# A change to a kernel

A Trainium2 kernel in raw Bass. Each change is traced through the code before it is run; then its result is given, and at the end why.

## The inputs

From the reference program:

~~~python
D_MODEL = 1024
BATCH = 1
SEQ = 1024
DEPTH = 2
CTX_LEN = 256
GRID_W = 64
WIN_HEADS = 8
WIN_KV_HEADS = 2
WIN_GROUP = WIN_HEADS // WIN_KV_HEADS
WIN_HEAD_DIM = 64
WINDOW = 128
BAND_BLOCK = 128
MLA_HEADS = 8
MLA_Q_RANK = 384
MLA_KV_RANK = 256
MLA_NOPE_DIM = 64
MLA_ROPE_DIM = 32
MLA_V_DIM = 64
QUERY_BLOCK = 128
N_EXPERTS = 16
CAPACITY_FACTOR = 2
EXPERT_FF = 1024
ROPE_THETA = 10000.0
LN_EPS = 1e-5
RMS_EPS = 1e-6
NEG_INF = -1e30
ALPHA = (2 * DEPTH) ** 0.25
BETA = (8 * DEPTH) ** -0.25
N_BRANCH = 2
WIN_Q_W = WIN_HEADS * WIN_HEAD_DIM
WIN_KV_W = WIN_KV_HEADS * WIN_HEAD_DIM
MLA_OUT_W = MLA_HEADS * MLA_V_DIM
WIN_SCALE = WIN_HEAD_DIM ** -0.5
MLA_SCALE = (MLA_NOPE_DIM + MLA_ROPE_DIM) ** -0.5
KEY_SIZES = [WIN_KV_W, WIN_KV_W, MLA_KV_RANK, MLA_ROPE_DIM]
QUERY_SIZES = [WIN_Q_W, MLA_Q_RANK, N_BRANCH * D_MODEL]
KEY_COLS = sum(KEY_SIZES)
IN_COLS = KEY_COLS + sum(QUERY_SIZES)
kernel_name = "hybrid_dit_gqa_mla_ecmoe"
_drawn_inputs = setup_inputs
def setup_inputs(seed: int = 0) -> dict:
    key = jax.random.key(seed)
    ks = jax.random.split(key, 24)
    f32 = jnp.float32
    L, D = DEPTH, D_MODEL
    def nrm(k, shape, scale):
        return jax.random.normal(k, shape, f32) * scale
    def gain(k, shape):
        return 1.0 + 0.02 * jax.random.normal(k, shape, f32)
    return {
        "x": nrm(ks[0], (BATCH, SEQ, D), 1.0),
        "c": nrm(ks[1], (BATCH, D), 1.0),
        "ctx": nrm(ks[2], (BATCH, CTX_LEN, D), 1.0),
        "c_ctx": nrm(ks[3], (D,), 1.0),
        "w_ada": nrm(ks[4], (L, D, 6 * D), 0.5 * D ** -0.5),
        "b_ada": nrm(ks[5], (L, 6 * D), 0.02),
        "w_in": nrm(ks[6], (L, D, IN_COLS), D ** -0.5),
        "attn_sink": nrm(ks[7], (L, WIN_HEADS), 0.5),
        "mla_q_norm": gain(ks[8], (L, MLA_Q_RANK)),
        "mla_kv_norm": gain(ks[9], (L, MLA_KV_RANK)),
        "w_uq": nrm(ks[10], (L, MLA_Q_RANK, MLA_HEADS * (MLA_NOPE_DIM + MLA_ROPE_DIM)), MLA_Q_RANK ** -0.5),
        "w_ukv": nrm(ks[11], (L, MLA_KV_RANK, MLA_HEADS * (MLA_NOPE_DIM + MLA_V_DIM)), MLA_KV_RANK ** -0.5),
        "w_oa": nrm(ks[12], (L, WIN_Q_W, D), WIN_Q_W ** -0.5),
        "w_ob": nrm(ks[13], (L, MLA_OUT_W, D), MLA_OUT_W ** -0.5),
        "w_out": nrm(ks[14], (L, D, D), BETA * D ** -0.5),
        "ln1_g": gain(ks[15], (L, D)),
        "ln1_b": nrm(ks[16], (L, D), 0.02),
        "w_router": nrm(ks[17], (L, D, N_EXPERTS), D ** -0.5),
        "w_exp_gate": nrm(ks[18], (L, N_EXPERTS, D, EXPERT_FF), D ** -0.5),
        "w_exp_up": nrm(ks[19], (L, N_EXPERTS, D, EXPERT_FF), D ** -0.5),
        "w_exp_down": nrm(ks[20], (L, N_EXPERTS, EXPERT_FF, D), BETA * EXPERT_FF ** -0.5),
        "ln2_g": gain(ks[21], (L, D)),
        "ln2_b": nrm(ks[22], (L, D), 0.02),
    }
def setup_inputs(seed=0):
    import zlib
    import numpy as np
    out = dict(_drawn_inputs(seed))
    spreads = {}
    factors = {'ctx': 8.0,
     'c_ctx': 4.205,
     'b_ada': 8.0,
     'attn_sink': 64.0,
     'mla_q_norm': 8.0,
     'mla_kv_norm': 8.0,
     'w_uq': 8.0,
     'w_oa': 2.807,
     'w_ob': 2.815}
    for name, (base, spread) in spreads.items():
        noise = np.random.default_rng([zlib.crc32(name.encode()), seed]).standard_normal(out[name].shape)
        drawn = base * np.exp(spread * noise) if base else spread * noise
        out[name] = __import__('jax').numpy.asarray(drawn.astype(out[name].dtype))
    for name, factor in factors.items():
        out[name] = (out[name] * factor).astype(out[name].dtype)
    return out
~~~

## The kernel

This version passes the check below. Parts that the changes do not touch are left out, as marked.

~~~python
from contextlib import ExitStack
import concourse.bass as bass
import numpy as np
from concourse import mybir
F32 = mybir.dt.float32
U32 = mybir.dt.uint32
ALU = mybir.AluOpType
ACT = mybir.ActivationFunctionType
AX = mybir.AxisListType
P = 128
D = 1024
KD = D // P
CTX, SEQ = 256, 1024
TOK = CTX + SEQ
TC, TT = CTX // P, TOK // P
DEPTH = 2
GRID_W = 64
WH, WKV, WD = 8, 2, 64
MH, NOPE, ROPE, MV = 8, 64, 32, 64
QR, KVR = 384, 256
MQ = NOPE + ROPE
# ... lines 22 to 26 left out
WSCALE = float(WD ** -0.5)
MSCALE = float(MQ ** -0.5)
C_KA, C_CKV, C_KR, C_QA, C_CQ, C_G = 0, 256, 512, 544, 1056, 1440
def ds(i, n):
    return slice(i, i + n) if isinstance(i, int) else bass.ds(i, n)
class Sems:
    def __init__(self, sems, before=None):
        self.sems, self.before = sems, before or {}
# ... lines 35 to 63 left out
def build(nc, a, out):
    with ExitStack() as ctx:
# ... lines 66 to 76 left out
        PS = ctx.enter_context(nc.psum_tensor("PS", [P, 8, 512], F32))
# ... lines 78 to 87 left out
        gcol = at(336, DEPTH, 5)
        epsc = at(346, 2)
        sinks = at(352, DEPTH, 2, WH)
        stat = at(384, 96)
        ones1 = at(480, 2)
        R = 512
# ... lines 94 to 111 left out
        w_uq = at(R + 11520, 3, MH * MQ)
# ... lines 113 to 115 left out
        rW = at(R + 17920, 10, WD)
        rC = at(R + 18560, 10, WD)
        latn = at(R + 19200, KVR + QR)
        latTt = at(R + 19840, 5, P)
        ksb = at(R + 20480, MH, MQ)
        qsb = at(R + 21248, MH, MQ)
        qWs = at(R + 22016, 4, P)
        qMs = at(R + 22528, MH, P)
        tmpm = at(R + 23552, 4, ROPE)
        junk = at(R + 23680, QR)
# ... lines 126 to 129 left out
        kaT = at(O + 15360, TOK + P)
# ... lines 131 to 134 left out
        PM = at(R + 10240, 2, 1280)
        PT = at(R + 12800, 40, P)
        PW = at(R + 17920, 1280)
# ... lines 138 to 240 left out
        def x_rows(l, t):
            if l:
                return xs_d[ds(t * P, P), :]
            if isinstance(t, int) and t < TC:
                return a["ctx"][0, t * P:(t + 1) * P, :]
            return a["x"][0, ds((t - TC) * P, P), :]
        def tiles(eng, body, first=0):
            for t in range(first, TC):
                body(t, t, False)
            with eng.Fori(TC, TT - 1) as t:
                body(t, t, False)
# ... lines 252 to 257 stand in the diff
        def led_pairs(l, eng, lead, body):
            lead(0, None if l == 0 else 0)
            if l == 0:
                body(0, 0, None, 0)
            for i in range(3):
                body(i + 1 - l, TC + i * 2, i, i + 1)
            body(4 - l, TC + 6, 3, None)
# ... lines 265 to 321 left out
        def _(sp):
            def ld(dst, src, sem):
                sp.dma_start(dst, src).then_inc(sem, 16)
# ... lines 325 to 331 left out
            def constants():
                for l in range(DEPTH):
                    with nc.allow_non_contiguous_dma(reason="five short columns"):
                        ld(gcol[:, l, 0:2], a["mla_kv_norm"][l].rearrange("(k p) -> p k", p=P), G["const_in"])
                        ld(gcol[:, l, 2:5], a["mla_q_norm"][l].rearrange("(k p) -> p k", p=P), G["const_in"])
                    ld(sinks[:, l, 0, :], a["attn_sink"][l:l + 1, :].to_broadcast([P, WH]), G["const_in"])
            def proj_weights(l):
                w = a["w_in"][l].rearrange("(k p) n -> p k n", p=P)
                parts = [(2, w_p1, w[:, :, C_KA:C_KR], "wp_in"),
# ... lines 341 to 344 left out
                         (8, w_uq, a["w_uq"][l].rearrange("(k p) n -> p k n", p=P), "wu_in")]
                return parts
            def tables(l):
                ld(tabs, a["rope"].rearrange("(t p) n -> p t n", p=P), L[l]["tab_in"])
            def ada_load(l, c, buf, u):
                cols = ds(c * 512, 512)
                ld(buf, a["w_ada"][l].rearrange("(k p) n -> p k n", p=P)[:, :, cols], G[f"ada_in{u}"])
                ld(adb[0:1, u, :], a["b_ada"][l:l + 1, cols], G[f"ada_in{u}"])
            def ada_store(l, c, u):
                sp.wait_ge(G["rowc"], c + (9 if l else -3))
                sp.nop(nofuse=True)
                for v in range(2):
                    ld(mod_d[l, ds(v * 48 + c * 4, 4), :], adr[v:P:32, u, :], G[f"mod_st{u}"])
            for l in range(DEPTH):
                s = L[l]
                for free, dst, src, sem in proj_weights(l):
                    if l:
                        sp.wait_ge(*L[l - 1]("au", 8 * (E - 1) + free))
                    ld(dst, src, s[sem])
# ... lines 364 to 367 left out
                def keep_x(t):
                    sp.wait_ge(*L[0]("g2", t + 1))
                    ld(xs_d[ds(t * P, P), :], xb, L[0]["out_st"])
                if l:
                    keep_x(0)
                def q_tile(t0, u):
                    ld(qMt[0:MQ, u].rearrange("p a b -> p (a b)"), qM_d[ds(t0 + u, 1)].rearrange("o p n -> (o p) n"), s[f"q_in{u}"])
                    ld(qWt[:, u].rearrange("p a b -> p (a b)"), qW_d[ds(t0 + u, 1)].rearrange("o p n -> (o p) n"), s[f"q_in{u}"])
                def step(t, n, last):
# ... lines 377 to 384 stand in the diff
                            ld(mask[:, u, P:], a["wmask"], s["m_in"])
                            ld(mask[:, u, 0:P], a["wmask"][:, 512:640], s["m_in"])
                    sp.wait_ge(*s("h_a", t + 1))
                    sp.wait_ge(*s("h_d", t + 1))
                    ld(hT_d[:, :, ds(t * P, P)], hts, s["h_st"])
                    if not last and l == 0:
                        sp.wait_ge(*s("xT", 2 * t + 2))
# ... lines 392 to 397 stand in the diff
                    ld(qM_d[ds(t, 1)].rearrange("o p n -> (o p) n"), qMs[0:MQ].rearrange("p a b -> p (a b)"), s["qM_st"])
                tiles(sp, step)
# ... lines 400 to 407 stand in the diff
                    if u == 0:
                        ld(mask[:, 0, 384:512], e, s["mk_in0"])
                    else:
                        ld(mask[:, 1, 0:P], e, s["mk_in1"])
                        ld(mask[:, 1, 640:768], e, s["mk_in1"])
                for u in range(2):
# ... lines 414 to 419 left out
                with sp.Fori(1, 4) as lp:
                    for u in range(2):
                        sp.wait_ge(*s("sM", of(l, lp - 1, 16, 48) + 24 * u + 24))
                        sp.nop(nofuse=True)
                        sp.wait_ge(*s("mxW", (lp - l) * 16 + 8 * u + 8))
                        sp.nop(nofuse=True)
                        q_tile(TC + lp * 2, u)
                        edges(lp, u)
                def weights(i, then=None):
                    for u in range(2):
# ... lines 430 to 433 left out
                        ld(mwt[:, u, 0:8, :], wg[:, :, 0, ds(f * P, P)], s[f"mw_in{u}"])
                        ld(mwt[:, u, 8:16, :], wg[:, :, 1, ds(f * P, P)], s[f"mw_in{u}"])
                        for g in range(2):
                            woa = a["w_oa"][l].rearrange("(g c d) n -> g d c n", g=2, d=WD)[g]
                            ld(mwt[g * WD:(g + 1) * WD, u, 16:20, :], woa[:, :, ds(f * P, P)], s[f"mw_in{u}"])
                        ld(mwt[:, u, 20:24, :], a["w_ob"][l].rearrange("(k p) n -> p k n", p=P)[:, :, ds(f * P, P)], s[f"mw_in{u}"])
# ... lines 440 to 463 left out
                def ring_load(e, c):
                    if c < 8:
                        src, blk = a["w_exp_up" if c % 2 else "w_exp_gate"][l], c // 2
                    else:
                        src, blk = a["w_exp_down"][l], c - 8
# ... lines 469 to 587 left out
        def _(pe):
            def mms(o, pairs_, start=True, stop=True):
                n = len(pairs_)
                for i, (lt, rh) in enumerate(pairs_):
                    m = pe.matmul(o, lt, rh, start=start and i == 0, stop=stop and i == n - 1)
                return m
            def tr(o, i):
                return pe.transpose(o, i, ident)
# ... lines 596 to 609 left out
            for l in range(DEPTH):
                s = L[l]
                def x_transposes(t):
                    if l:
                        pe.wait_ge(*L[0]("g2", t + 1))
                    else:
                        pe.wait_ge(*s("x_in", (t + 1) * 16))
                    for c in range(2):
                        for k in range(4):
                            m = tr(PS[:, 4 + c, k * P:(k + 1) * P], xb[:, (c * 4 + k) * P:(c * 4 + k + 1) * P])
                        m.then_inc(s["xT"], 1)
                x_transposes(0)
                if l == 0:
                    pe.wait_ge(G["silc"], 2)
                    def columns(c):
                        pe.wait_ge(G["adR"], c + 1)
                        return tr(PS[:, 7, c * P:(c + 1) * P], adt[:, c, :])
# ... lines 627 to 632 left out
                    pe.wait_ge(G["mod1"], 1)
                pe.wait_ge(*s("wp_in", 16))
                def step(t, n, last):
                    pe.wait_ge(*s("h_a", t + 1))
                    pe.wait_ge(*s("h_d", t + 1))
                    if not (isinstance(t, int) and t == 0):
# ... lines 639 to 645 stand in the diff
                        pe.wait_ge(*L[0]("ylat", 2 * E))
                    mms(PS[:, 2, q0:416], [(hts[:, k, :], w_p2[:, k, q0:416]) for k in range(KD)]).then_inc(s["p2"], 1)
                    if kv_only:
                        pe.nop(nofuse=True).then_inc(s["p0"], 1)
# ... lines 650 to 666 stand in the diff
                    mms(PS[:, 6, :], [(latTt[:, k, :], w_ukv[:, k, 512:1024]) for k in range(2)]).then_inc(s["ukv"], 1)
                    if not last:
# ... lines 669 to 681 stand in the diff
                    for g in (1, 0):
# ... lines 683 to 688 stand in the diff
                            m = tr(PS[0:MQ, 3 + g, h * P:(h + 1) * P], qsb[:, g * 4 + h, :])
                        m.then_inc(s["tQ"], 1)
                tiles(pe, step)
                pe.wait_ge(*s("kT_cp", 2 * TT))
                pe.wait_ge(*s("qM_cp", 2 * TT))
                pe.wait_ge(*s("qW_cp", TT))
                pe.wait_ge(*s("ka_cp", TT))
                def scores(p, lp, n, part):
# ... lines 697 to 699 left out
                    if part == "W":
# ... lines 701 to 705 left out
                        def rows(g):
                            return slice(g * WD, (g + 1) * WD)
# ... lines 708 to 718 left out
                        def context():
                            free()
                            for g in range(2):
                                pe.matmul(PS[:, b + 2 * g, 0:CTX], qWt[rows(g), u, c, :], kaT[rows(g), 0:CTX], start=True, stop=True).then_inc(s["sW"], 1)
# ... lines 723 to 726 left out
                    def some(i):
# ... lines 728 to 737 left out
                        pe.matmul(PS[:, b + i, 0:cn], qMt[0:MQ, u, h, :], kT[0:MQ, h, i * 512:i * 512 + cn], start=True, stop=True).then_inc(s["sM"], 1)
                    return [lambda i=i: some(i) for i in order]
                def transposes(p, lp, n, part, ahead=False):
                    N = p * 8 + n
                    full = lp is not None
                    src = {"A": PM[:, 0], "W": PW, "B": PM[:, 1]}[part]
# ... lines 744 to 763 left out
                    def some(ci, a0, a1):
# ... lines 765 to 771 left out
                        m.then_inc(s["tr"], 1)
# ... lines 773 to 922 left out
                def logits(t):
                    pe.wait_ge(*s("rt_cp", t - TL[l][0] + 1))
                    b = 6 if kind(t) else 7
                    pe.matmul(PS[:, b, ds(t * E, E)], rts, fold, start=True, stop=True).then_inc(s["lg"], 1)
# ... lines 927 to 1097 left out
        def _(act):
# ... lines 1099 to 1102 left out
            for c in range(4):
                act.wait_ge(G["adS"], c + 1)
                A(adt[:, c, :], PS[:, (0, 1, 2, 6)[c], 0:P], ACT.Copy).then_inc(G["adR"], 1)
            for l in range(DEPTH):
                s = L[l]
                def h_half(t, sem_val=None):
                    v = kind(t)
# ... lines 1110 to 1113 left out
                    for k in range(4):
                        m = A(hts[:, k, :], PS[:, 4, k * P:(k + 1) * P], ACT.Identity,
                              scale=modT[:, l, v, 1, k:k + 1], bias=modT[:, l, v, 0, k:k + 1])
                    m.then_inc(s["h_a"], 1)
                def norm_x(t):
                    q = L[0]
                    act.wait_ge(*q("st2", t + 1))
                    A(stat[:, 24:25], stat[:, 27:28], ACT.Sqrt, bias=epsc[:, 0:1]).then_inc(q["sq2"], 1)
                    act.wait_ge(*q("rs2", t + 1))
                    A(o2[:, 0, :], z2[:, 1 if isinstance(t, int) and t == 1 else 0, :], ACT.Identity, scale=stat[:, 12:13], bias=stat[:, 13:14]).then_inc(q["n2"], 1)
                act.wait_ge(G["mod1"], 1 + 2 * l)
                act.wait_ge(G["bars"], 1)
                if l:
                    norm_x(0)
                h_half(0)
                act.wait_ge(G["bars"], 3)
                def step(t, n, last):
# ... lines 1131 to 1148 stand in the diff
                    m.then_inc(s["latc_a"], 1)
                    if not last:
                        h_half(t + 1)
                    for i, g in enumerate((1, 0)):
                        act.wait_ge(*s("ukv", 2 * t + i + 1))
                        if i == 0 and not (isinstance(t, int) and t == 0):
                            act.wait_ge(*s("tK", 2 * t))
                        src = PS[:, 5 + g, :].rearrange("p (h c) -> p h c", h=4)
# ... lines 1157 to 1166 stand in the diff
                tiles(act, step)
                def expo(p, lp, n, part):
                    N, st, b = p * 8 + n, stat_at(n), score_set(part, n)
                    full = lp is not None
                    if part == "W":
                        nk = 640 if full else CTX
                        for g in range(2):
                            act.wait_ge(*s("mxW", 2 * N + 1 + g))
                            A(PW[:, g * nk:(g + 1) * nk], PW[:, g * nk:(g + 1) * nk], ACT.Exp, bias=stat[:, st["negW"] + g:st["negW"] + g + 1],
                              accum_out=stat[:, st["sums"] + g:st["sums"] + g + 1]).then_inc(s["pW"], 1)
                        act.wait_ge(*s("es", N + 1))
                        A(stat[:, st["tot"]:st["tot"] + 2], stat[:, st["es"]:st["es"] + 2], ACT.Exp).then_inc(s["tot"], 1)
# ... lines 1179 to 1182 left out
                    A(PM[:, g, 0:nk], flat(b)[:, 0:nk], ACT.Exp, bias=stat[:, st["negM"] + g:st["negM"] + g + 1],
                      accum_out=stat[:, st["sums"] + 2 + g:st["sums"] + 3 + g]).then_inc(s["pM"], 1)
                def copy_chunks(p, lp, n, part):
                    full = lp is not None
                    for ci, (a0, a1) in enumerate(chunks(part, full)):
                        if full and ci in ON_DVE[part]:
                            continue
                        act.wait_ge(*s("tr", tr_count(l, lp, n, part, ci)))
                        A(PT[:, place(part, n, a0):place(part, n, a1), :].rearrange("p a b -> p (a b)"), turned(part, n, ci, a1 - a0), ACT.Copy).then_inc(s["pt_a"], 1)
                def rows_sum(p, n):
# ... lines 1193 to 1196 left out
                    A(RT.rearrange("p a b -> p (a b)"), PS[:, out_bank(n), 256:512], ACT.Copy).then_inc(s["rt_o"], 1)
# ... lines 1198 to 1219 left out
                def merge_block(i, u):
# ... lines 1221 to 1223 left out
                    if cx:
# ... lines 1225 to 1227 left out
                        A(adr[:, u, :], PS[:, 2, 0:P], ACT.Copy).then_inc(G["rowc"], 1)
# ... lines 1229 to 1235 left out
                    A(sg[:, 1, :], PS[:, 2, :], ACT.Copy).then_inc(s["sg"], 1)
                    A(sg[:, 0, :], PS[:, 2, :], ACT.Copy).then_inc(s["sg"], 1)
# ... lines 1238 to 1245 left out
                def ln_a(t, last=False):
# ... lines 1247 to 1250 left out
                    A(stat[:, 7:8], stat[:, 9:10], ACT.Sqrt, bias=epsc[:, 0:1]).then_inc(s["lnr"], 1)
                    act.wait_ge(*s("lnb", n + 1))
                    A(xn, zt, ACT.Identity, scale=stat[:, 10:11], bias=stat[:, 11:12]).then_inc(s["lnn"], 1)
# ... lines 1254 to 1257 left out
                def scaled(t):
# ... lines 1259 to 1262 left out
                    A(zs, x1t, ACT.Copy, scale=ALPHA).then_inc(s["z_set"], 1)
                def tr_a(t):
# ... lines 1265 to 1269 left out
                    for k in range(4):
                        m = A(h2t[:, k, :], PS[:, 2, k * P:(k + 1) * P], ACT.Identity,
                              scale=lng[:, v, 0, k:k + 1], bias=lng[:, v, 1, k:k + 1])
                    m.then_inc(s["h2a"], 1)
                def logits_a(t):
                    act.wait_ge(*s("rt", t - TL[l][0] + 1))
                    A(rts, PS[:, 4, 0:P], ACT.Copy).then_inc(s["rt_cp"], 1)
# ... lines 1277 to 1282 left out
                def ada_rows(c, u, nth, b):
                    act.wait_ge(G["ada"], 8 + c + 1)
                    act.wait_ge(G[f"mod_st{u}"], 4 * 32 + 32 * nth)
                    A(adr[:, u, :], PS[:, b, 0:P], ACT.Copy).then_inc(G["rowc"], 1)
# ... lines 1287 to 1290 left out
                A(lnc, PS[:, 7, 0:16] if l else PS[:, 7, 64:80], ACT.Copy).then_inc(G["modT_cp"], 1)
# ... lines 1292 to 1319 left out
                A(cand, PS[:, 2, 0:64], ACT.Copy).then_inc(s["sel_up"], 1)
# ... lines 1321 to 1324 left out
                def rows_a(e):
# ... lines 1326 to 1328 left out
                    for k in range(4):
                        m = A(xgT[:, k, 0:P], PS[:, 0, k * P:(k + 1) * P], ACT.Identity,
                              scale=modT[:, l, 0, 4, k:k + 1], bias=modT[:, l, 0, 3, k:k + 1])
                    if l == 0:
                        act.wait_ge(*s("xgT", 2 * e + 2))
                        for k in range(KD):
                            m = A(xgT[:, k, P:N], PS[:, 2, k * 32:(k + 1) * 32], ACT.Identity,
                                  scale=modT[:, l, 1, 4, k:k + 1], bias=modT[:, l, 1, 3, k:k + 1])
# ... lines 1337 to 1345 left out
                def roots_a(b):
                    r = slice(group(b)[0], group(b)[-1] + 1)
                    A(zroot[:, r], zsq[:, r], ACT.Sqrt, scale=1.0 / D, bias=epsc[:, 0:1]).then_inc(s["sq2"], 1)
                def scaled_a(n):
                    act.wait_ge(*s("rs2", 1 if n < EARLY else 3))
                    A(z_tile(n), z_tile(n), ACT.Identity, scale=zrs[:, n:n + 1], bias=znm[:, n:n + 1]).then_inc(s["n2"], 1)
                def row_roots(slot, n):
                    act.wait_ge(*s("rs2", slot + 2))
                    A(froot[:, slot:slot + n], fvar[:, slot:slot + n], ACT.Sqrt, bias=epsc[:, 0:1]).then_inc(s["sq2"], 1)
                def expert(e, last):
# ... lines 1356 to 1367 left out
                    if l == 0 and isinstance(e, int) and e == 0:
                        act.wait_ge(G["modT"], 2)
                        A(modT[:, 1].rearrange("p v a b -> p (v a b)"), PS[:, 7, 0:96], ACT.Copy).then_inc(G["modT_cp"], 1)
# ... lines 1371 to 1379 left out
                    A(UU[:, 0, :], PS[:, 5, 0:256], ACT.Copy).then_inc(s["sil"], 1)
# ... lines 1381 to 1391 left out
        def _(dve):
# ... lines 1393 to 1397 left out
            dve.memset(epsc[:, 1:2], RMS_EPS).then_inc(G["bars"], 1)
# ... lines 1399 to 1414 left out
            def norm_x(t):
# ... lines 1416 to 1424 left out
                dve.bn_aggr(stat[:, 26:28], stat[:, 32:44]).then_inc(q["st2"], 1)
# ... lines 1426 to 1428 left out
                dve.tensor_scalar(stat[:, 13:14], stat[:, 26:27], stat[:, 12:13], -1.0, ALU.mult, ALU.mult).then_inc(q["rs2"], 1)
# ... lines 1430 to 1436 left out
            def rope(dst, src, table, h, half, tmp):
                w = 4 * half
                C = table[:, 0:w]
                S = table[:, w:2 * w]
                x = src.rearrange("p h (a s n) -> p h a s n", a=2, s=2)
                t = tmp.rearrange("p h (a s n) -> p h a s n", a=2, s=2)
                Sv = S.rearrange("p (a s n) -> p a s n", a=2, s=2)
                TTR(dst, src, C.unsqueeze(1).to_broadcast([P, h, w]), ALU.mult)
                for i in range(2):
                    if h == 1:
                        TTR(t[:, 0, :, i, :], x[:, 0, :, 1 - i, :], Sv[:, :, i, :], ALU.mult)
                    else:
                        TTR(t[:, :, :, i, :], x[:, :, :, 1 - i, :], Sv[:, :, i, :].unsqueeze(1).to_broadcast([P, h, 2, half]), ALU.mult)
                dve.drain()
                return TTR(dst, dst, tmp, ALU.add)
            for l in range(DEPTH):
                s = L[l]
                def zeros():
                    dve.memset(kaT[:, TOK:], 0.0)
                    dve.memset(va[:, TT, :], 0.0)
                    dve.drain()
                def h_half(t):
                    v = kind(t)
# ... lines 1460 to 1463 left out
                    for k in range(4):
                        m = dve.tensor_scalar(hts[:, 4 + k, :], PS[:, 5, k * P:(k + 1) * P], modT[:, l, v, 1, 4 + k:5 + k],
                                              modT[:, l, v, 0, 4 + k:5 + k], ALU.mult, ALU.add)
                    m.then_inc(s["h_d"], 1)
                h_half(0)
                if l == 0:
                    dve.wait_ge(G["const_in"], 16 * 6)
                    for i in range(DEPTH):
                        dve.tensor_scalar(sinks[:, i, 1, :], sinks[:, i, 0, :], -1.0, None, ALU.mult).then_inc(G["bars"], 1)
                def step(t, n, last):
                    tab = tabs[:, ds(t, 1), :].rearrange("p o n -> p (o n)")
                    if l and not last:
                        norm_x(t + 1)
# ... lines 1477 to 1487 stand in the diff
                    if not (isinstance(t, int) and t == 0):
                        dve.wait_ge(*s("tW", t))
                    dve.tensor_copy(va[:, ds(t, 1), :].rearrange("p o n -> p (o n)"), PS[:, 1, P:2 * P])
# ... lines 1491 to 1502 stand in the diff
                        dve.wait_ge(*s("uq", 2 * t + g + 1))
                        src = PS[:, 3 + g, 0:384].rearrange("p (h c) -> p h c", h=4)
                        dve.tensor_copy(qsb[:, g * 4:(g + 1) * 4, 0:NOPE], src[:, :, 0:NOPE])
                        m = rope(qsb[:, g * 4:(g + 1) * 4, NOPE:], src[:, :, NOPE:], tab[:, 128:192], 4, 8, tmpm)
                        dve.drain() if g == 0 else None
# ... lines 1508 to 1515 stand in the diff
                tiles(dve, step)
                dve.wait_ge(*s("m_in", 64))
                def maxima(p, lp, n, part, between):
                    st, b, g = stat_at(n), score_set(part, n), "AB".index(part)
                    neg = stat[:, st["negM"] + g:st["negM"] + g + 1]
                    if lp is None:
# ... lines 1522 to 1532 left out
                def copy_chunk(p, lp, n, part, ci=0):
# ... lines 1534 to 1536 left out
                    dve.wait_ge(*s("tr", tr_count(l, lp, n, part, ci)))
                    dve.tensor_copy(PT[:, place(part, n, a0):place(part, n, a1), :].rearrange("p a b -> p (a b)"), turned(part, n, ci, a1 - a0)).then_inc(s["pt_d"], 1)
                def masked(p, lp, n, prev=None):
# ... lines 1540 to 1546 left out
                    if prev:
                        dve.wait_ge(*s("tr", tr_count(l, *prev, "W", len(chunks("W", prev[0] is not None)) - 1)))
                    for g in range(2):
                        c0 = (0, (896 if full else 1024))[g]
                        m0 = (P, (0 if full else P))[g]
                        dve.nop(nofuse=True)
                        dve.tensor_tensor_reduce(out=PW[:, g * nk:(g + 1) * nk], in0=flat(b)[:, c0:c0 + nk], in1=mask[:, u, m0:m0 + nk],
                                                 scale=WSCALE, scalar=-3.0e38, op0=ALU.add, op1=ALU.max, accum_out=stat[:, 30 + g:31 + g])
                        dve.drain()
                        h = 4 * g + c
                        dve.tensor_scalar(stat[:, st["negW"] + g:st["negW"] + g + 1], stat[:, 30 + g:31 + g], -1.0, sinks[:, l, 1, h:h + 1],
                                          ALU.mult, ALU.min).then_inc(s["mxW"], 1)
                    dve.drain()
                    both = sinks[:, l, 0, :].rearrange("p (g c) -> p g c", g=2)[:, :, c]
                    TTR(stat[:, st["es"]:st["es"] + 2], stat[:, st["negW"]:st["negW"] + 2], both, ALU.add).then_inc(s["es"], 1)
# ... lines 1562 to 1569 left out
                def repeated(n):
                    st = stat_at(n)
                    dve.drain()
                    dve.tensor_copy(rcb.rearrange("p j (g d) -> p (j g) d", g=2), stat[:, st["rc"]:st["rc"] + 4].unsqueeze(2).to_broadcast([P, 4, 64])).then_inc(s["rc"], 1)
                def results(p, t0, n):
                    dve.wait_ge(*s("rt_o", p * 8 + n + 1))
                    TTR(oT[:, :, n % 4, ds((t0 + n // 4) * P, P)], PS[:, out_bank(n), 0:256].rearrange("p (a b) -> p a b", a=2), RT, ALU.mult).then_inc(s["ob"], 1)
# ... lines 1577 to 1612 left out
                def merge_block(f, u, n):
                    cx = 1 - l
                    (a0, an), (b0, bn) = CH[l][-2:]
                    W = mwt[:, u]
# ... lines 1617 to 1683 left out
                def ln_d(t, last=False):
# ... lines 1685 to 1687 left out
                    TTR(zt, PS[:, 0:2, :].rearrange("p b n -> p (b n)"), m2b[:, v, :], ALU.mult).then_inc(s["y_used"], 1)
                    dve.drain()
                    dve.wait_ge(*s("xr_in", (n + 1) * 16))
                    dve.scalar_tensor_tensor(out=zt, in0=xr, scalar=ALPHA, in1=zt, op0=ALU.mult, op1=ALU.add).then_inc(s["zs"], 1)
# ... lines 1692 to 1695 left out
                    dve.bn_aggr(stat[:, 8:10], stat[:, 12:24]).then_inc(s["lnv"], 1)
# ... lines 1697 to 1699 left out
                    dve.tensor_scalar(stat[:, 11:12], stat[:, 8:9], stat[:, 10:11], -1.0, ALU.mult, ALU.mult).then_inc(s["lnb"], 1)
# ... lines 1701 to 1724 left out
                def softmax_a(ts, n0, count, dst, bank):
# ... lines 1726 to 1730 left out
                    TTR(dst, lg, stat[:, n0:n0 + m].unsqueeze(2).to_broadcast([P, m, E]), ALU.subtract).then_inc(s["sm_m"], 1)
# ... lines 1732 to 1745 left out
                def context_step(t):
                    if t == TC + 1:
                        softmax_a(range(TC), 40, TC, affc, 6)
                    if t == TC + 2:
                        softmax_b(affc, TC, 40, 1)
                        TTR(affc, affc, stat[:, 40:40 + TC].unsqueeze(2).to_broadcast([P, TC, E]), ALU.mult).then_inc(s["aff"], 1)
# ... lines 1752 to 1783 left out
                TTR(affp[:, TC:, :].rearrange("p (t h) e -> p h t e", h=2), afft[:, TC:, :].rearrange("p (h t) e -> p h t e", h=2),
                    stat[:, 32:40].rearrange("p (h t) -> p h t", h=2).unsqueeze(3).to_broadcast([P, 2, 4, E]), ALU.mult).then_inc(s["aff"], 1)
# ... lines 1786 to 1879 left out
                def roots_d(b):
# ... lines 1881 to 1884 left out
                    TTR(znm[:, r], zneg[:, r], zrs[:, r], ALU.mult).then_inc(s["rs2"], 1)
                def gain(n):
                    dve.wait_ge(*s("n2", n + 1))
                    TTR(z_tile(n), z_tile(n), gb2[:, 0, :], ALU.mult).then_inc(s["gm"], 1)
# ... lines 1889 to 1908 left out
                def row_scaled(i, r):
                    slot = 2 * i + r
                    dve.scalar_tensor_tensor(out=zrow[i][:, r, :], in0=zrow[i][:, r, :], scalar=frs[:, slot:slot + 1], in1=gbh[:, 1, :],
                                             op0=ALU.mult, op1=ALU.add).then_inc(G["fz"], 1)
                def rows_out(e, last):
# ... lines 1914 to 1929 left out
                    if l == 0:
                        dve.wait_ge(*s("yt", 8 * e + 1))
                        dve.scalar_tensor_tensor(out=Yc, in0=PS[:, 7, 0:256], scalar=affC[:, ds(e, 1)], in1=m5c,
                                                 op0=ALU.mult, op1=ALU.mult).then_inc(s["yctx"], 1)
# ... lines 1934 to 1978 left out
                def expert(e, last):
# ... lines 1980 to 1982 left out
                    for f in range(KD):
                        dve.wait_ge(*s("sil", e * 9 + f + 1))
                        TTR(actT[:, f, 0:N], silb[:, f % 2, 0:N], PS[:, 3 + f % 2, N:2 * N], ALU.mult).then_inc(s["act"], 1)
# ... lines 1986 to 2012 left out
        def _(pool):
# ... lines 2014 to 2018 left out
            for l in range(DEPTH):
                s = L[l]
                tl = TL[l][0]
                pool.wait_ge(*s("kT_cp", 2 * TT))
                pool.wait_ge(*s("qM_cp", 2 * TT))
                pool.wait_ge(*s("qW_cp", TT))
                pool.wait_ge(*s("ka_cp", TT))
# ... lines 2026 to 2028 left out
                def near_keys(lp, u):
                    b = lp * 2 + u + 1
                    pool.tensor_copy(kwm[:, u, CTX:512], kaT[:, ds(b * P, 2 * P)]).then_inc(s["kw"], 1)
                    pool.tensor_copy(kwf[:, u, :], kaT[:, ds((b + 2) * P, P)]).then_inc(s["kw"], 1)
                    pool.tensor_copy(vw[:, u], va[:, ds(b, 3), :]).then_inc(s["kw"], 1)
# ... lines 2034 to 2039 left out
                def take(t):
# ... lines 2041 to 2048 left out
                    for c in range(2):
                        if not (isinstance(n, int) and n == 1):
                            pool.wait_ge(*s("y" if c else "y_mid", n))
                        pool.tensor_copy(mst[:, c * 4:c * 4 + 4, :], mrgT[:, c * 4:c * 4 + 4, ds(t * P, P)]).then_inc(s["mst"], 1)
# ... lines 2053 to 2090 left out
                def bias(n):
# ... lines 2092 to 2137 left out
                if l == 0:
                    pool.wait_ge(*s("sc", 32 * E))
                    with pool.Fori(TC, TT) as t:
                        pool.wait_ge(*s("n2", t))
                        pool.dma_start(z2[:, 0, :], z_d[ds(t * P, P), :]).then_inc(s["z_in0"], 16)
_INS = ["x", "c", "ctx", "c_ctx", "w_ada", "b_ada", "w_in", "attn_sink", "mla_q_norm", "mla_kv_norm", "w_uq", "w_ukv",
        "w_oa", "w_ob", "w_out", "ln1_g", "ln1_b", "w_router", "w_exp_gate", "w_exp_up", "w_exp_down", "ln2_g", "ln2_b"]
def _tables():
# ... lines 2146 to 2157 left out
    rope = np.concatenate([still, lat], 0).astype(np.float32)
# ... lines 2159 to 2183 left out
~~~

## The check

Each version is built for the chip and then run in the instruction-level simulator with its race detector on. The run must end, and the outputs must be finite and agree with the reference within bounds. A version can fail by a data race, a semaphore race, a deadlock, NaN or inf, wrong values, a read of memory that it has not written, or a refusal by the build. The simulator fills memory that was never written with NaN and refuses most reads of bytes that still belong to an earlier tile.

## Change 1, to the kernel above

~~~diff
--- before.py
+++ after.py
@@ -252,6 +252,10 @@
             body(TT - 1, TT - 1, True)
         def kind(t):
             return 1 if isinstance(t, int) and t < TC else 0
+        def keys_only(l, t):
+            return l == DEPTH - 1 and kind(t) == 1
+        def stored(l, t):
+            return 16 * (t - TC if l == DEPTH - 1 else t)
         def mod_bc(l, v, part):
             r = (v * 6 + part) * KD
             return mod_d[l, r:r + KD, :].rearrange("(o k) p -> o (k p)", o=1).to_broadcast([P, D])
@@ -377,8 +381,8 @@
                     if last:
                         if l:
                             sp.wait_ge(*L[0]("g2", TT))
-                        sp.wait_ge(*s("qM_st", 16 * (TT - 1)))
-                        sp.wait_ge(*s("qW_st", 16 * (TT - 1)))
+                        sp.wait_ge(*s("qM_st", stored(l, TT - 1)))
+                        sp.wait_ge(*s("qW_st", stored(l, TT - 1)))
                         for u in range(2):
                             q_tile(TL[l][0], u)
                         for u in range(2):
@@ -392,6 +396,8 @@
                         ld(xb, x_rows(l, t + 1), s["x_in"])
                     if not last and l:
                         keep_x(t + 1)
+                    if keys_only(l, t):
+                        return
                     sp.wait_ge(*s("qW_cp", t + 1))
                     ld(qW_d[ds(t, 1)].rearrange("o p n -> (o p) n"), qWs.rearrange("p a b -> p (a b)"), s["qW_st"])
                     sp.wait_ge(*s("qM_cp", 2 * t + 2))
@@ -400,8 +406,8 @@
                 sp.wait_ge(*s("h_st", 16 * TT))
                 if l:
                     sp.wait_ge(*L[0]("out_st", 16 * TT))
-                sp.wait_ge(*s("qM_st", 16 * TT))
-                sp.wait_ge(*s("qW_st", 16 * TT))
+                sp.wait_ge(*s("qM_st", stored(l, TT)))
+                sp.wait_ge(*s("qW_st", stored(l, TT)))
                 sp.wait_ge(*s("m_in", 64))
                 def edges(lp, u):
                     e = a["edge"][u, ds(lp, 1)].rearrange("o p n -> (o p) n")
@@ -639,7 +645,7 @@
                         pe.wait_ge(*s("norm", t))
                         pe.wait_ge(*s("ka_cp", t))
                     mms(PS[:, 1, :], [(hts[:, k, :], w_p1[:, k, :]) for k in range(KD)]).then_inc(s["p1"], 1)
-                    kv_only = l == DEPTH - 1 and isinstance(t, int) and t < TC
+                    kv_only = keys_only(l, t)
                     q0 = 384 if kv_only else 0
                     pe.wait_ge(*s("wk_in", 16 * 2))
                     if l and isinstance(t, int) and t == 0:
@@ -650,17 +656,22 @@
                     else:
                         pe.wait_ge(*s("wq_in", 16))
                         mms(PS[:, 0, :], [(hts[:, k, :], w_q[:, k, :].rearrange("p (g j d) -> p j g d", g=2, j=4)) for k in range(KD)]).then_inc(s["p0"], 1)
+                    if kv_only:
+                        if t:
+                            pe.wait_ge(*s("kT_cp", 2 * t))
+                        x_transposes(t + 1)
                     pe.wait_ge(*s("norm", t + 1))
                     if not (isinstance(t, int) and t == 0):
                         pe.wait_ge(*s("qW_cp", t))
                         pe.wait_ge(*s("qM_cp", 2 * t))
                         pe.wait_ge(*s("kT_cp", 2 * t))
                     for k in range(2):
-                        tr(PS[:, 7, k * P:(k + 1) * P], latn[:, k * P:(k + 1) * P])
-                    for k in range(1 if kv_only else 3):
-                        m = tr(PS[:, 3, k * P:(k + 1) * P], latn[:, KVR + k * P:KVR + (k + 1) * P])
+                        m = tr(PS[:, 7, k * P:(k + 1) * P], latn[:, k * P:(k + 1) * P])
+                    if not kv_only:
+                        for k in range(3):
+                            m = tr(PS[:, 3, k * P:(k + 1) * P], latn[:, KVR + k * P:KVR + (k + 1) * P])
                     m.then_inc(s["latT"], 1)
-                    if not last:
+                    if not last and not kv_only:
                         x_transposes(t + 1)
                     pe.wait_ge(*s("latc_a", t + 1))
                     pe.wait_ge(*s("wu_in", 16 * 2))
@@ -669,13 +680,16 @@
                         pe.wait_ge(*s("h_d", t + 2))
                         pe.wait_ge(*s("h_a", t + 2))
                     mms(PS[:, 5, :], [(latTt[:, k, :], w_ukv[:, k, 0:512]) for k in range(2)]).then_inc(s["ukv"], 1)
-                    pe.wait_ge(*s("latc_d", t + 1))
-                    for h in range(2):
-                        n = MQ if kv_only else 384
-                        mms(PS[:, 3 + h, 0:n], [(latTt[:, 2 + k, :], w_uq[:, k, h * 384:h * 384 + n]) for k in range(1 if kv_only else 3)]).then_inc(s["uq"], 1)
+                    if kv_only:
+                        pe.nop(nofuse=True).then_inc(s["uq"], 2)
+                    else:
+                        pe.wait_ge(*s("latc_d", t + 1))
+                        for h in range(2):
+                            mms(PS[:, 3 + h, 0:384], [(latTt[:, 2 + k, :], w_uq[:, k, h * 384:h * 384 + 384]) for k in range(3)]).then_inc(s["uq"], 1)
                     pe.wait_ge(*s("ropeW", t + 1))
-                    for k in range(4):
-                        tr(PS[:, 7, k * P:(k + 1) * P], rW[:, 2 * k:2 * k + 2, :])
+                    if not kv_only:
+                        for k in range(4):
+                            tr(PS[:, 7, k * P:(k + 1) * P], rW[:, 2 * k:2 * k + 2, :])
                     tr(PS[:, 1, 0:P], rW[:, 8:10, :]).then_inc(s["tW"], 1)
                     pe.wait_ge(*s("kr", t + 1))
                     pe.wait_ge(*s("kn", t + 1))
@@ -683,6 +697,9 @@
                         for h in range(4):
                             m = tr(PS[0:MQ, 5 + g, h * P:(h + 1) * P], ksb[:, g * 4 + h, :])
                         m.then_inc(s["tK"], 1)
+                    if kv_only:
+                        pe.nop(nofuse=True).then_inc(s["tQ"], 2)
+                        return
                     pe.wait_ge(*s("qro", t + 1))
                     for g in range(2):
                         for h in range(4):
@@ -1131,18 +1148,24 @@
                     if l and not last:
                         norm_x(t + 1)
                     act.wait_ge(*s("p1", t + 1))
+                    kv_only = keys_only(l, t)
                     A(junk[:, 0:KVR], PS[:, 1, 256:512], ACT.Square, accum_out=stat[:, 0:1])
                     act.drain()
-                    act.wait_ge(*s("p2", t + 1))
-                    A(junk[:, 0:QR], PS[:, 2, 0:QR], ACT.Square, accum_out=stat[:, 1:2])
-                    act.drain()
-                    A(stat[:, 2:3], stat[:, 0:1], ACT.Sqrt, scale=1.0 / KVR, bias=epsc[:, 1:2])
-                    A(stat[:, 3:4], stat[:, 1:2], ACT.Sqrt, scale=1.0 / QR, bias=epsc[:, 1:2]).then_inc(s["rms"], 1)
+                    if not kv_only:
+                        act.wait_ge(*s("p2", t + 1))
+                        A(junk[:, 0:QR], PS[:, 2, 0:QR], ACT.Square, accum_out=stat[:, 1:2])
+                        act.drain()
+                    m = A(stat[:, 2:3], stat[:, 0:1], ACT.Sqrt, scale=1.0 / KVR, bias=epsc[:, 1:2])
+                    if not kv_only:
+                        m = A(stat[:, 3:4], stat[:, 1:2], ACT.Sqrt, scale=1.0 / QR, bias=epsc[:, 1:2])
+                    m.then_inc(s["rms"], 1)
                     act.wait_ge(*s("rstd", t + 1))
                     if not (isinstance(t, int) and t == 0):
                         act.wait_ge(*s("latT", t))
-                    A(latn[:, 0:KVR], PS[:, 1, 256:512], ACT.Copy, scale=stat[:, 4:5])
-                    A(latn[:, KVR:], PS[:, 2, 0:QR], ACT.Copy, scale=stat[:, 5:6]).then_inc(s["norm"], 1)
+                    m = A(latn[:, 0:KVR], PS[:, 1, 256:512], ACT.Copy, scale=stat[:, 4:5])
+                    if not kv_only:
+                        m = A(latn[:, KVR:], PS[:, 2, 0:QR], ACT.Copy, scale=stat[:, 5:6])
+                    m.then_inc(s["norm"], 1)
                     act.wait_ge(*s("latT", t + 1))
                     for k in range(2):
                         m = A(latTt[:, k, :], PS[:, 7, k * P:(k + 1) * P], ACT.Copy, scale=gcol[:, l, k:k + 1])
@@ -1157,10 +1180,13 @@
                         A(V[:, ds(t, 1), g * 256:(g + 1) * 256].rearrange("p o (h c) -> p (o h) c", h=4), src[:, :, NOPE:], ACT.Copy)
                         m = A(ksb[:, g * 4:(g + 1) * 4, 0:NOPE], src[:, :, 0:NOPE], ACT.Copy)
                     m.then_inc(s["kn"], 1)
-                    act.wait_ge(*s("tW", t + 1))
-                    if not (isinstance(t, int) and t == 0):
-                        act.wait_ge(*s("qW_st", 16 * t))
-                    A(qWs.rearrange("p a b -> p (a b)"), PS[:, 7, :], ACT.Copy).then_inc(s["qW_cp"], 1)
+                    if kv_only:
+                        act.nop(nofuse=True).then_inc(s["qW_cp"], 1)
+                    else:
+                        act.wait_ge(*s("tW", t + 1))
+                        if not (isinstance(t, int) and t == TC * l):
+                            act.wait_ge(*s("qW_st", stored(l, t)))
+                        A(qWs.rearrange("p a b -> p (a b)"), PS[:, 7, :], ACT.Copy).then_inc(s["qW_cp"], 1)
                     for i, g in enumerate((1, 0)):
                         act.wait_ge(*s("tK", 2 * t + i + 1))
                         A(kT[0:MQ, g * 4:(g + 1) * 4, ds(t * P, P)], PS[0:MQ, 5 + g, :].rearrange("p (h c) -> p h c", h=4), ACT.Copy).then_inc(s["kT_cp"], 1)
@@ -1477,11 +1503,17 @@
                     if last:
                         zeros()
                     dve.wait_ge(*s("rms", t + 1))
-                    dve.reciprocal(stat[:, 4:6], stat[:, 2:4]).then_inc(s["rstd"], 1)
-                    dve.wait_ge(*s("latT", t + 1))
-                    for k in range(3):
-                        m = dve.tensor_scalar(latTt[:, 2 + k, :], PS[:, 3, k * P:(k + 1) * P], gcol[:, l, 2 + k:3 + k], None, ALU.mult)
-                    m.then_inc(s["latc_d"], 1)
+                    kv_only = keys_only(l, t)
+                    kv = slice(4, 5 if kv_only else 6)
+                    dve.reciprocal(stat[:, kv], stat[:, 2:3 if kv_only else 4]).then_inc(s["rstd"], 1)
+                    if kv_only:
+                        dve.wait_ge(*s("norm", t + 1))
+                        dve.nop(nofuse=True).then_inc(s["latc_d"], 1)
+                    else:
+                        dve.wait_ge(*s("latT", t + 1))
+                        for k in range(3):
+                            m = dve.tensor_scalar(latTt[:, 2 + k, :], PS[:, 3, k * P:(k + 1) * P], gcol[:, l, 2 + k:3 + k], None, ALU.mult)
+                        m.then_inc(s["latc_d"], 1)
                     if not last:
                         h_half(t + 1)
                     dve.wait_ge(*s("p0", t + 1))
@@ -1491,12 +1523,19 @@
                     if isinstance(t, int) and t == 0:
                         dve.wait_ge(*s("tab_in", 16))
                     src = PS[:, 0:2, :].rearrange("p b n -> p (b n)")[:, 0:640].rearrange("p (h c) -> p h c", c=WD)
-                    rope(rW, src, tab[:, 0:128], 10, 16, rC).then_inc(s["ropeW"], 1)
+                    heads = slice(8 if kv_only else 0, 10)
+                    rope(rW[:, heads], src[:, heads], tab[:, 0:128], 2 if kv_only else 10, 16, rC[:, heads]).then_inc(s["ropeW"], 1)
                     rope(krr.unsqueeze(1), PS[:, 2, QR:QR + ROPE].unsqueeze(1), tab[:, 128:192], 1, 8, krt.unsqueeze(1))
                     dve.drain()
                     if not (isinstance(t, int) and t == 0):
                         dve.wait_ge(*s("tK", 2 * t))
                     dve.tensor_copy(ksb[:, :, NOPE:], krr.unsqueeze(1).to_broadcast([P, MH, ROPE])).then_inc(s["kr"], 1)
+                    if kv_only:
+                        dve.nop(nofuse=True).then_inc(s["qro"], 1)
+                        dve.wait_ge(*s("tW", t + 1))
+                        dve.tensor_copy(kaT[:, ds(t * P, P)], PS[:, 1, 0:P]).then_inc(s["ka_cp"], 1)
+                        dve.nop(nofuse=True).then_inc(s["qM_cp"], 2)
+                        return
                     if not (isinstance(t, int) and t == 0):
                         dve.wait_ge(*s("tQ", 2 * t))
                     for g in range(2):
@@ -1508,8 +1547,8 @@
                     m.then_inc(s["qro"], 1)
                     dve.wait_ge(*s("tW", t + 1))
                     dve.tensor_copy(kaT[:, ds(t * P, P)], PS[:, 1, 0:P]).then_inc(s["ka_cp"], 1)
-                    if not (isinstance(t, int) and t == 0):
-                        dve.wait_ge(*s("qM_st", 16 * t))
+                    if not (isinstance(t, int) and t == TC * l):
+                        dve.wait_ge(*s("qM_st", stored(l, t)))
                     for g in range(2):
                         dve.wait_ge(*s("tQ", 2 * t + g + 1))
                         dve.tensor_scalar(qMs[0:MQ, g * 4:(g + 1) * 4, :].rearrange("p a b -> p (a b)"), PS[0:MQ, 3 + g, :], MSCALE, None, ALU.mult).then_inc(s["qM_cp"], 1)
~~~

### Trace

1. The hunks, in order.
- Helpers: `keys_only` is true for l=1, t=0,1. `stored` gives 16t for l=0 and 16(t−2) for l=1.
- SP: the `qM_st`/`qW_st` waits use `stored`; key-only tiles skip both query stores and the `qW_cp`/`qM_cp` waits.
- PE: on key-only tiles `x_transposes(t+1)` (banks 4, 5) moves before the `norm` wait; the bank 3 transposes, `uq` matmuls, bank 7 rW transposes and `tQ` transposes go; nops raise `uq` and `tQ` by 2.
- ACT: the bank 2 Square, Sqrt and copy go; a nop raises `qW_cp`, with no `tW` wait.
- DVE: one-column reciprocal; `norm` wait and nop for `latc_d`; rope on heads 8:10; nops for `qro`, `qM_cp`.

2. Counts at l=1. Per key-only tile: `uq` +2, `tQ` +2, `qM_cp` +2, `qro`, `qW_cp`, `latc_d`, `latT`, `norm`, `rms` +1 each, as before. Stores happen for t=2..9, eight of them: 128 = stored(1,10). The last-tile wait is stored(1,9) = 112, the stores of t=2..8. ACT and DVE wait stored(1,t) before overwriting `qWs`/`qMs`: t=3 gives 16, the store of tile 2; t=9 gives 112. For l=0 `TC * l` is 0 and every value is unchanged.

3. First full tile. `tiles` runs `Fori(TC, TT - 1)`, so t=2 is a register and `isinstance(t, int) and t == TC * l` is false. The wait is emitted as `qW_st >= 0` plus whatever base `s(...)` adds (lines 35 to 63 are left out); nothing has to be incremented in layer 1 to meet it. The expression 16*(t−2) has the same form as `(t - TC) * P` in `x_rows`. No earlier layer-1 store reads `qWs` there.

4. Deadlock from the early `x_transposes(t+1)`? At l=1 it waits `L[0]("g2", t + 2)`. ACT and DVE both open the step with `norm_x(t + 1)`, before `p1` and `rms`. From SP, that chain needs `keep_x(t)` at most, which SP issues in the previous step or before the loop. It needs nothing that PE issues after this point. DVE's `norm >= t+1` follows its own `rstd` increment, which ACT needs for `norm`. The order is acyclic.

5. Banks 4 and 5 under the early transposes. Readers of tile t's x in those banks are covered by `h_a`, `h_d >= t+1` at the top of PE's step. Bank 5 also holds tile t−1's `tK` result, read by ACT's `kT` copy. For t=1 the new `pe.wait_ge(*s("kT_cp", 2 * t))` covers it. Bank 4 no longer takes `uq` or `tQ` output for tile 0. At t=0 `x_transposes(0)` already wrote both banks in this layer.

6. `hts` overwritten by DVE's `h_half(t+1)` while PE still reads it? The `latT` wait is gone. `dve.wait_ge(*s("norm", t + 1))` remains, but ACT no longer waits `p2` before `norm`, so `norm` covers only the `p1` matmuls. The `p2` matmuls also read `hts`. `h_half` must wait on `xT` (lines 1460 to 1463 are left out), and `xT` is raised by the transposes, issued after the `p2` matmuls. The Trainium skill, "PSUM — Partial Sum Buffer", states that matmuls start and complete in program order. The same order covers DVE's read of `PS[:, 2, QR:QR + ROPE]`.

7. Bank 1, ACT against DVE. ACT reads `PS[:, 1, 256:512]` last in the `latn` copy, which carries `norm`. DVE reads `PS[:, 1, P:2 * P]` for `va`, after its `norm` wait. The rope source `src[:, 8:10]` is flat columns 512:640, which is bank 1 columns 0:128, written by `p1`. Bank 0, unwritten on these tiles, is no longer read. PE's `tr(PS[:, 1, 0:P], rW[:, 8:10, :])` waits `ropeW`, and the next `p1` waits `norm` and `ka_cp`. Bank 1 is ordered throughout.

8. Bank 2. The `p2` matmul of tile t+1 overwrites the columns DVE read for `krr`. PE waited `kr >= t+1` in step t, and `kr` sits on a copy after `dve.drain()`. ACT no longer reads the bank at t=0,1.

9. Bank 7, t=0 to t=1. PE writes `PS[:, 7, 0:256]` in step 0; ACT copies it to `latTt` and raises `latc_a`; PE waits `latc_a >= 1` before `ukv`. Step 1's and step 2's transposes come later on PE, so the nop on `qW_cp` is not the only guard. The same page warns that an increment on a nop is no completion signal, so each nop is tested: `uq` and `tQ` have no reader on these tiles except `tQ >= 2t` at t=2, guarding `qsb`, which no key-only instruction reads; `qM_cp` guards bank 3, also untouched; `latc_d` and `qro` are not waited on for these tiles.

10. ACT waits removed. Without `tW`, ACT goes to `tK >= 2t+i+1`, which guards its own bank 5/6 reads. `latn[:, 0:KVR]` is rewritten after `latT >= t`, now raised by the last bank 7 transpose, its last reader. `stat[:, 2:3]` is rewritten in step t+1 after ACT waited `rstd >= t+1`. `stat[:, 4:5]` is rewritten after `rms >= t+2`, and DVE waited `norm >= t+1` before that.

11. Can a wait be met by different increments? `qW_cp` comes only from ACT, `qM_cp` only from DVE, `uq` and `tQ` only from PE. At t=1 PE waits `qW_cp >= 1` and `qM_cp >= 2`; the next increments by nop follow ACT's `ukv` wait and DVE's `tW` wait of tile 1, both later than PE's waits. `uq`: the nop of tile 1 is issued at the sequencer, and the tile 2 increments come after. `qro` and `latc_d`: PE skips them at t=0,1; at t=2 it waits for 3, which only the real instruction supplies. `tQ >= 4` at t=2 is met exactly by the two nops. `ka_cp` and the following nop raise different semaphores.

12. rW reuse. DVE rewrites `rW` after `tW >= t`. `rC[:, 8:10]` is written by rope before its read, with a drain between. Shapes: dst [128,2,64], table broadcast [128,2,64], one PSUM input each.

13. Unwritten reads. `q_tile(TL[l][0], u)` loads rows of `qM_d`, `qW_d`. `TL` is left out; `led_pairs` at l=1 runs only tiles from TC, so rows 2 and 3, stored under the 112 wait. `latTt[:, 2:5]`, `latn[:, KVR:]` and `stat[:, 5]` are first read at t=2 after being written there. Bank 2 columns 0:384 and bank 0 are now unread on tiles where PE does not write them. Keys and values (`kaT`, `va`, `V`, `kT`) are computed as before, so outputs should not change.

14. Weighing. No certain fault appears. The riskiest new access is the early write of bank 5 at t=1, closed by `kT_cp >= 2 * t`; next is DVE's `hts` write without `latT`, resting on `xT` and matmul order, with the wait lines left out. A data race there or a complaint over the zero-valued waits is possible but not shown. The version is expected to pass.

Verdict before the run: it passes the check (chance of passing: 70 in 100).

### Result

The version passed the check. It also gave the right result on a Trainium2 chip.

## Why change 1 passed

A near version failed with a data race:

~~~text
PsumBankConflict: PSUM bank conflict (core 0): DVE READ(PS) and the earlier Activation READ(PS) both use PSUM bank 1, partitions 0-31, and nothing orders them: the earlier instruction is Activation instruction #1131 and engine DVE is only synchronized with Activation instructions through #1130.
Prior Instruction I-14399 : ACT Activation wait:S[rstd]>=11 out=[dt.float32@arena_set+19712:[[53200, 128], [1, 256]]] in=[dt.float32@PS_set+768:[[4096, 128], [1, 256]], 0, dt.float32@arena_set+388:[[53200, 128], [1, 1]], 0] func=ActivationFunctionType.Copy  update:S[norm]++1
[cut]
~~~

From that version to this one:

~~~diff
--- before.py
+++ after.py
@@ -1508,4 +1508,5 @@
                     dve.reciprocal(stat[:, kv], stat[:, 2:3 if kv_only else 4]).then_inc(s["rstd"], 1)
                     if kv_only:
+                        dve.wait_ge(*s("norm", t + 1))
                         dve.nop(nofuse=True).then_inc(s["latc_d"], 1)
                     else:
~~~

The weak place is PSUM bank 1 on key-only tiles. ACT reads `PS[:, 1, 256:512]` in the `latn[:, 0:KVR]` copy, which raises `norm`. DVE reads `PS[:, 1, P:2 * P]` for `va`, then columns 0:128 in the rope.

In the earlier kernel, and still on full tiles, DVE's `latT` wait ordered these reads, since PE waits on `norm` before raising `latT`. The change drops that wait on key-only tiles and moves `x_transposes(t + 1)` ahead of PE's `norm` wait, so `xT` cannot carry the order either. The new `dve.wait_ge(*s("norm", t + 1))` restores it.

The near version lacks only that line. Its message names an ACT Copy of 256 columns at `PS_set+768` (512 + 256, bank 1) that updates `norm`: the `latn` copy. `rstd>=11` likely means tile 0 of layer 1, after ten layer-0 tiles. DVE is synchronized only through #1130, likely the Sqrt raising `rms`. The DVE instruction is cut from the message; it is likely the `va` copy.

The rule stands in the Trainium skill, "PSUM — Partial Sum Buffer", and the message agrees: two engines on one bank and quadrant at the same time collide, even two reads of disjoint columns. No chip run of the near version is shown.

The trace in hindsight. Step 7 decided it: DVE reads bank 1 "after its `norm` wait". Step 14 ranked bank 5 and `hts` as riskiest and omitted bank 1, the one risk a run exposed.

Step 9 is false in "`qM_cp` guards bank 3, also untouched": the reads are `PS[0:MQ, 3 + g, :]`, banks 3 and 4, and `x_transposes` writes bank 4. No harm follows, as key-only tiles make no such read.

Steps 3, 4, 6 and 13 rested on left-out lines (`s(...)`, `norm_x`, the assumed `xT` wait, `TL`). The pass shows the checker accepts the first-tile waits of step 3, whatever base `s(...)` adds, and finds no `hts` race; it does not confirm the assumed wait.

To carry over. When a branch drops a wait or replaces an instruction with a nop, list what that wait ordered indirectly through a third engine. Check every PSUM bank that ACT and DVE both read, disjoint columns included, for a remaining wait that orders the later read after the earlier one, directly or through a third engine, or an explicit drain with a signal.
